# A change to a kernel

A Trainium2 kernel in Tile. Each change is traced through the code before it is run; then its result is given, and at the end why.

## The inputs

From the reference program:

~~~python
D_MODEL = 1024
BATCH = 1
SEQ = 512
DEPTH = 2
SC_WIDTH = D_MODEL // 2
SC_KERNEL = 3
MLA_HEADS = 8
MLA_NOPE = 64
MLA_ROPE = 32
MLA_V = 64
MLA_Q_RANK = 384
MLA_KV_RANK = 256
ROPE_BASE = 10000.0
Q_BLOCK = 128
IN_COLS = 3 * SC_WIDTH + MLA_Q_RANK + MLA_KV_RANK + MLA_ROPE
MIX_WIDTH = SC_WIDTH + MLA_HEADS * MLA_V
CONF_KERNEL = 31
CONF_WIDTH = D_MODEL
D_FF = 4 * D_MODEL
N_EVEN = (DEPTH + 1) // 2
N_ODD = DEPTH // 2
EPS = 1e-6
kernel_name = "hybrid_shortconv_mla_conformer_encoder"
_drawn_inputs = setup_inputs
def setup_inputs(seed: int = 0) -> dict:
    key = jax.random.key(seed)
    ks = jax.random.split(key, 24)
    def nrm(k, shape, fan_in):
        return jax.random.normal(k, shape, jnp.float32) * (fan_in ** -0.5)
    def gain(k, shape):
        return 1.0 + 0.05 * jax.random.normal(k, shape, jnp.float32)
    def bias(k, shape):
        return 0.02 * jax.random.normal(k, shape, jnp.float32)
    x = jax.random.normal(ks[0], (BATCH, SEQ, D_MODEL), jnp.float32)
    offsets = jax.random.randint(ks[1], (BATCH, 1), 0, SEQ, dtype=jnp.int32)
    positions = jnp.arange(SEQ, dtype=jnp.int32)[None, :] + offsets
    return {
        "x": x,
        "positions": positions,
        "sandwich_gains": gain(ks[2], (DEPTH, 4, D_MODEL)),
        "even_w_in": nrm(ks[3], (N_EVEN, D_MODEL, IN_COLS), D_MODEL),
        "even_sc_kernel": nrm(ks[4], (N_EVEN, SC_KERNEL, SC_WIDTH), SC_KERNEL),
        "even_q_norm": gain(ks[5], (N_EVEN, MLA_Q_RANK)),
        "even_w_uq": nrm(ks[6], (N_EVEN, MLA_Q_RANK, MLA_HEADS * (MLA_NOPE + MLA_ROPE)), MLA_Q_RANK),
        "even_kv_norm": gain(ks[7], (N_EVEN, MLA_KV_RANK)),
        "even_w_ukv": nrm(ks[8], (N_EVEN, MLA_KV_RANK, MLA_HEADS * (MLA_NOPE + MLA_V)), MLA_KV_RANK),
        "even_w_out": nrm(ks[9], (N_EVEN, MIX_WIDTH, D_MODEL), MIX_WIDTH),
        "odd_w_pw1": nrm(ks[10], (N_ODD, D_MODEL, 2 * CONF_WIDTH), D_MODEL),
        "odd_b_pw1": bias(ks[11], (N_ODD, 2 * CONF_WIDTH)),
        "odd_w_dw": nrm(ks[12], (N_ODD, CONF_KERNEL, CONF_WIDTH), CONF_KERNEL),
        "odd_b_dw": bias(ks[13], (N_ODD, CONF_WIDTH)),
        "odd_ln_g": gain(ks[14], (N_ODD, CONF_WIDTH)),
        "odd_ln_b": bias(ks[15], (N_ODD, CONF_WIDTH)),
        "odd_w_pw2": nrm(ks[16], (N_ODD, CONF_WIDTH, D_MODEL), CONF_WIDTH),
        "odd_b_pw2": bias(ks[17], (N_ODD, D_MODEL)),
        "mlp_w1": nrm(ks[18], (DEPTH, D_MODEL, D_FF), D_MODEL),
        "mlp_w2": nrm(ks[19], (DEPTH, D_FF, D_MODEL), D_FF),
    }
def setup_inputs(seed=0):
    import zlib
    import numpy as np
    out = dict(_drawn_inputs(seed))
    spreads = {}
    factors = {'even_q_norm': 8.0,
     'even_kv_norm': 8.0,
     'odd_b_pw1': 5.112,
     'odd_b_dw': 2.779,
     'odd_ln_b': 5.453,
     'odd_b_pw2': 3.38}
    for name, (base, spread) in spreads.items():
        noise = np.random.default_rng([zlib.crc32(name.encode()), seed]).standard_normal(out[name].shape)
        drawn = base * np.exp(spread * noise) if base else spread * noise
        out[name] = __import__('jax').numpy.asarray(drawn.astype(out[name].dtype))
    for name, factor in factors.items():
        out[name] = (out[name] * factor).astype(out[name].dtype)
    return out
~~~

## The kernel

This version passes the check below. Lines that stand in the diff are not repeated here, as marked.

~~~python
from contextlib import ExitStack
import numpy as np
import concourse.bass as bass
import concourse.tile as tile
from concourse import mybir
from concourse._compat import with_exitstack
F32 = mybir.dt.float32
F32R = mybir.dt.float32r
I32 = mybir.dt.int32
AF = mybir.ActivationFunctionType
ALU = mybir.AluOpType
AX = mybir.AxisListType
P = 128
T = 512
D = 1024
NC = D // P
NB = T // P
H = 8
NOPE = 64
ROPE = 32
EPS = 1e-6
SCALE = float((NOPE + ROPE) ** -0.5)
CK = 31
# ... lines 24 to 29 stand in the diff
C2 = float(np.float32(np.round((TWO_PI - C1) * 2.0**21) / 2.0**21))
C3 = float(np.float32(TWO_PI - C1 - C2))
PI_DOWN = 3.1415925
V_GAIN = 0
V_QN = V_GAIN + 64
V_KVN = V_QN + 3
V_SC = V_KVN + 2
V_BPW1 = V_SC + 12
V_BDW = V_BPW1 + 16
V_LNG = V_BDW + 8
V_LNB = V_LNG + 8
V_BPW2 = V_LNB + 8
V_DW = V_BPW2 + 8
NV = V_DW + 8 * CK
K_ID = 0
K_SEL = 128
K_ONE = 256
K_FREQ = 257
K_HALF = 258
K_A = 259
# ... lines 50 to 98 stand in the diff
        nc.scalar.activation(hi, src, AF.Copy, scale=1.0 if scale is None else scale)
        if scale is None:
            eng.tensor_tensor(out=lo, in0=src, in1=hi.bitcast(F32), op=ALU.subtract)
        else:
            nc.vector.scalar_tensor_tensor(
                out=lo, in0=src, scalar=scale, in1=hi.bitcast(F32), op0=ALU.mult, op1=ALU.subtract
            )
    def mm(acc, terms):
        n = len(terms)
        for i, ((sh, sl), (mh, ml)) in enumerate(terms):
# ... lines 109 to 236 stand in the diff
    )
    nc.vector.tensor_scalar(
        out=kk, in0=ang, scalar1=float(1.0 / TWO_PI), scalar2=MAGIC, op0=ALU.mult, op1=ALU.add
    )
    nc.vector.tensor_scalar(out=kk, in0=kk, scalar1=-MAGIC, scalar2=None, op0=ALU.add)
    for c in (C1, C2, C3):
        nc.vector.scalar_tensor_tensor(
            out=ang, in0=kk, scalar=-c, in1=ang, op0=ALU.mult, op1=ALU.add
        )
    nc.vector.tensor_scalar(
        out=ang, in0=ang, scalar1=-PI_DOWN, scalar2=PI_DOWN, op0=ALU.max, op1=ALU.min
    )
    nc.scalar.activation(kk, ang, AF.Sin, scale=kst[:, K_HALF : K_HALF + 1])
    nc.vector.tensor_scalar(
        out=z,
        in0=kk,
        scalar1=kst[:, K_A : K_A + 1],
        scalar2=kst[:, K_B : K_B + 1],
        op0=ALU.mult,
        op1=ALU.add,
    )
    nc.vector.tensor_tensor(out=z, in0=z, in1=kk, op=ALU.mult)
# ... lines 259 to 299 stand in the diff
        for k in (1, 2):
            nc.vector.scalar_tensor_tensor(
                out=v,
                in0=cx[:, k : k + T],
                scalar=col(V_SC + i * 3 + k),
                in1=v,
                op0=ALU.mult,
# ... lines 307 to 492 stand in the diff
        w.reshape(k // P, P, m // P, P).transpose(2, 1, 0, 3).reshape(m // P, P, k)
    )
def _cols(v):
    return np.ascontiguousarray(v.reshape(-1, P).T)
def _consts():
    half = ROPE // 2
    inv = (1.0 / np.power(np.float32(10000.0), np.arange(half, dtype=np.float32) / half)).astype(np.float32)
    k = np.zeros((P, NK), np.float32)
    k[:, K_ID : K_ID + P] = np.eye(P)
    for m in range(P):
        j, base = m % 32, (m // 64) * 64
        k[base + j, K_SEL + m] = 1.0
        k[base + 32 + j, K_SEL + m] = 1.0
    k[:, K_ONE] = 1.0
    for p in range(P):
        j, s = p % 32, (p // 32) % 2
        k[p, K_FREQ] = inv[j % half]
        if s == 0:
            k[p, K_HALF], k[p, K_A], k[p, K_B], k[p, K_C] = 0.5, -2.0, 0.0, 1.0
        else:
            k[p, K_HALF], k[p, K_A], k[p, K_B], k[p, K_C] = 1.0, 0.0, (-1.0 if j < half else 1.0), 0.0
    return k
def _pack(i):
    i = {n: np.asarray(v) for n, v in i.items()}
    half = ROPE // 2
    swap = np.r_[half:ROPE, 0:half]
    win = i["even_w_in"][0]
    b, c, x = (win[:, n * 512 : (n + 1) * 512] for n in range(3))
    lat = win[:, 1536:2176]
    kr = win[:, 2176:2208]
    kr2 = np.concatenate([kr, kr[:, swap]], axis=1)
    parts = [lat, kr2, kr2]
    for n in range(4):
        s = slice(n * P, (n + 1) * P)
        parts += [c[:, s], x[:, s], b[:, s]]
    uq = i["even_w_uq"][0].reshape(384, H, NOPE + ROPE)
    heads = []
    for h in range(H):
        nope, pe = uq[:, h, :NOPE], uq[:, h, NOPE:]
        rot = [pe, pe[:, swap]]
        heads += [nope] + rot if h % 2 == 0 else rot + [nope]
    ukv = i["even_w_ukv"][0].reshape(256, H, 128)
    wk = np.ascontiguousarray(ukv[:, :, :NOPE].reshape(256, 512))
    wv = ukv[:, :, NOPE:].reshape(2, P, 512).transpose(1, 0, 2).reshape(P, 1024)
    dw = i["odd_w_dw"][0]
    vecs = [
        _cols(i["sandwich_gains"]),
        _cols(i["even_q_norm"]),
        _cols(i["even_kv_norm"]),
        i["even_sc_kernel"][0].reshape(3, 4, P).transpose(2, 1, 0).reshape(P, 12),
        _cols(i["odd_b_pw1"]),
        _cols(i["odd_b_dw"]),
        _cols(i["odd_ln_g"]),
        _cols(i["odd_ln_b"]),
        _cols(i["odd_b_pw2"]),
        dw.reshape(CK, NC, P).transpose(2, 1, 0).reshape(P, NC * CK),
    ]
    w2 = i["mlp_w2"].reshape(2, 4, D, D)
    return {
        "xT": np.ascontiguousarray(i["x"][0].T),
        "positions": np.ascontiguousarray(i["positions"]),
        "consts": _consts(),
        "vecs": np.ascontiguousarray(np.concatenate(vecs, axis=1)),
        "win": _blocks(np.concatenate(parts, axis=1)),
        "wq": _blocks(np.concatenate(heads, axis=1)),
        "wk": _blocks(wk),
        "wv": np.ascontiguousarray(wv),
        "wout": _blocks(i["even_w_out"][0]),
        "pw1": _blocks(i["odd_w_pw1"][0]),
        "pw2": _blocks(i["odd_w_pw2"][0]),
        "w1": np.stack([_blocks(i["mlp_w1"][n]) for n in range(2)]),
        "w2": np.stack([np.stack([_blocks(w2[n, g]) for g in range(4)]) for n in range(2)]),
    }
def kernel(**inputs):
    import concourse.bacc as bacc
    from concourse.bass_utils import run_bass_kernel_spmd
    nc = bacc.Bacc("TRN2", target_bir_lowering=False, num_devices=1)
    arrays, args = {}, {}
    for name, v in _pack(inputs).items():
        arrays[f"in_{name}"] = v
        args[name] = nc.dram_tensor(
            f"in_{name}", v.shape, mybir.dt.from_np(v.dtype), kind="ExternalInput"
        ).ap()
    out = nc.dram_tensor("out_0", (D, T), F32, kind="ExternalOutput").ap()
    with tile.TileContext(nc) as tc:
        trunk(tc, args, out)
    r = run_bass_kernel_spmd(nc, [arrays], core_ids=[0])
    return np.ascontiguousarray(r.results[0]["out_0"].T)[None]
~~~

## The check

Each version is built for the chip and then run in the instruction-level simulator with its race detector on. The run must end, and the outputs must be finite and agree with the reference within bounds. A version can fail by a data race, a semaphore race, a deadlock, NaN or inf, wrong values, a read of memory that it has not written, or a refusal by the build. The simulator fills memory that was never written with NaN and refuses most reads of bytes that still belong to an earlier tile. Tile gives a tile its slot at its first write; tiles of one tag take their slots in the order in which the code first writes them, while other ready work may be reordered; a deadlock over slots is found when the kernel is built. The race detector takes semaphore waits and drains, with what follows from them, as order. Queue order serves between TensorE's matmuls and transposes, except in the row-tile case below; on another engine it does not order a compute instruction's write after an earlier compute instruction's read, whatever the distance. It also counts as data races, when nothing orders them, two engines on one PSUM bank and 32-partition quadrant, reads included; two matmuls from different row tiles of one tiling mode into one bank and quadrant; and two Pool instructions in which different Q7 cores both read or both write the same 16 partitions, the cores being counted from each operand's start partition. A wait on an engine's compute instruction covers its earlier compute instructions. Most reads of SBUF or PSUM bytes last written under another tensor's name are refused, padding included.

## Change 1, to the kernel above

~~~diff
--- before.py
+++ after.py
@@ -24,6 +24,12 @@
 HALO = CK // 2
 UW = T + 2 * HALO + 2
 STRIP = 1024
+N_W = 8
+N_RAW = 2
+CONV = [("pe", 0, 31), ("v", 1, 0, 240, 3), ("v", 2, 0, 240, 3), ("v", 1, 240, 512, 3), ("v", 2, 240, 512, 3), ("out", 0), ("pe", 3, 31), ("v", 4, 0, 512, 6), ("v", 5, 0, 512, 6), ("out", 3), ("pe", 7, 10), ("v", 6, 0, 256, 6), ("out", 7), ("v", 7, 0, 256, 4)]
+CONV_B = [("v", 6, 256, 512, 6), ("v", 7, 256, 512, 4)]
+CHAIN = {"sq": 3, "acc1": 2, "t": 2, "t2": 2}
+BANKS = {"S": 3, "pj": 2, "o": 1, "mi": 2}
 MAGIC = 12582912.0
 TWO_PI = 2.0 * np.pi
 C1 = 6.28125
@@ -50,49 +56,84 @@
 K_B = 260
 K_C = 261
 NK = 262
+class Seg:
+    def __init__(self, lo, hi, bw):
+        self.lo, self.hi, self.bw = lo, hi, bw
+        self.w, self.nb = hi - lo, (hi - lo) // bw
+    @property
+    def sl(self):
+        return slice(self.lo, self.hi)
+    def blocks(self):
+        return [(b, slice(self.lo + b * self.bw, self.lo + (b + 1) * self.bw)) for b in range(self.nb)]
+FULL = Seg(0, T, P)
+HALVES = (Seg(0, 256, P), Seg(256, T, P))
+class Win:
+    def __init__(self, t, lo=0):
+        self.t, self.lo = t, lo
+    def __getitem__(self, s):
+        return self.t[:, s.start - self.lo : s.stop - self.lo]
 @with_exitstack
 def trunk(ctx: ExitStack, tc: tile.TileContext, a, out: bass.AP):
     nc = tc.nc
     cp = ctx.enter_context(tc.tile_pool(name="cp", bufs=1))
     wp = ctx.enter_context(tc.tile_pool(name="wp", bufs=1))
     ap = ctx.enter_context(tc.tile_pool(name="ap", bufs=1))
-    sp = ctx.enter_context(tc.tile_pool(name="sp", bufs=4))
+    sp = ctx.enter_context(tc.tile_pool(name="sp", bufs=1))
     pp = ctx.enter_context(tc.tile_pool(name="pp", bufs=1, space=bass.MemoryType.PSUM))
     uid = [0]
-    def act(dt=F32, tag="act", bufs=62, w=T):
+    scope = {}
+    def new(pool, tag, bufs, w=T, dt=F32):
         uid[0] += 1
-        return ap.tile([P, w], dt, tag=tag, bufs=bufs, name=f"{tag}{uid[0]}")
-    def pair():
-        return act(F32R), act(F32R)
-    def ps(tag="mm", bufs=6):
-        uid[0] += 1
-        return pp.tile([P, T], F32, tag=tag, bufs=bufs, name=f"{tag}{uid[0]}")
+        return pool.tile([P, w], dt, tag=tag, bufs=bufs, name=f"{tag}{uid[0]}")
+    def phase(name, acc, **tags):
+        pool = tc.tile_pool(name=name, bufs=1, reuse_waits="tile")
+        scope.update(sb=pool.__enter__(), tags=tags, acc=acc, turn=0, raws=0, sum=nc.vector)
+        return pool
+    def tmp(kind, dt=F32):
+        if kind in CHAIN:
+            return new(ap, kind, CHAIN[kind], 256, dt)
+        tag, bufs, w = scope["tags"][kind]
+        return new(scope["sb"], tag, bufs, w, dt)
+    def ps(tag):
+        return new(pp, tag, BANKS[tag])
+    def accum():
+        scope["turn"] += 1
+        return ps(scope["acc"][scope["turn"] % len(scope["acc"])])
     def misc():
-        return ps("mi", 2)
+        return ps("mi")
+    def xt():
+        return new(ap, "x", NC)
+    def ht(dt=F32):
+        return new(ap, "h", 2 * NC, dt=dt)
+    def mt(dt=F32):
+        return new(ap, "m", NC, dt=dt)
+    def hpair():
+        return Win(ht(F32R)), Win(ht(F32R))
     def small(w=NB):
-        uid[0] += 1
-        return sp.tile([P, w], F32, tag=f"s{w}", bufs=24, name=f"s{uid[0]}")
+        return new(sp, f"s{w}", 16, w)
     kst = cp.tile([P, NK], F32, name="kst")
     vec = cp.tile([P, NV], F32, name="vec")
-    nc.sync.dma_start(kst, a["consts"])
     ident = kst[:, K_ID : K_ID + P]
     sel = kst[:, K_SEL : K_SEL + P]
     one = kst[:, K_ONE : K_ONE + 1]
     def col(i, n=1):
         return vec[:, i : i + n]
-    def load_x():
-        xs = [act() for _ in range(NC)]
-        for j in range(NC):
-            nc.scalar.dma_start(xs[j], a["xT"][j * P : (j + 1) * P, :])
-        return xs
-    def strip(src, n=STRIP):
-        uid[0] += 1
-        raw = wp.tile([P, n], F32, tag="raw", bufs=3, name=f"raw{uid[0]}")
-        hi = wp.tile([P, n], F32R, tag="whi", bufs=6, name=f"whi{uid[0]}")
-        lo = wp.tile([P, n], F32R, tag="wlo", bufs=6, name=f"wlo{uid[0]}")
+    def load_x(t, j):
+        nc.sync.dma_start(t.t, a["xT"][j * P : (j + 1) * P, :])
+    def strip(src, eng=None, pool=None, extra=None):
+        n = src.shape[-1]
+        pool, pre, bufs = (wp, "w", N_W) if extra is None else (scope["sb"], "e", extra)
+        scope["raws"] += 1
+        more = scope["tags"].get("raw")
+        if more and scope["raws"] % (N_RAW + more[1]) < more[1]:
+            raw = tmp("raw")[:, :n]
+        else:
+            raw = new(wp, "raw", N_RAW, STRIP)[:, :n]
+        hi = new(pool, pre + "hi", bufs, STRIP, F32R)[:, :n]
+        lo = new(pool, pre + "lo", bufs, STRIP, F32R)[:, :n]
         nc.sync.dma_start(raw, src)
         nc.scalar.activation(hi, raw, AF.Copy)
-        nc.gpsimd.tensor_tensor(out=lo, in0=raw, in1=hi.bitcast(F32), op=ALU.subtract)
+        (eng or nc.gpsimd).tensor_tensor(out=lo, in0=raw, in1=hi.bitcast(F32), op=ALU.subtract)
         return hi, lo
     def split(dst, src, eng, scale=None):
         hi, lo = dst
@@ -109,128 +150,178 @@
             nc.tensor.matmul(acc, sh, mh, start=i == 0, stop=False)
             nc.tensor.matmul(acc, sh, ml, start=False, stop=False)
             nc.tensor.matmul(acc, sl, mh, start=False, stop=i == n - 1)
-    def linear(w, xs, cols=P):
-        acc = ps()
+    def linear(w, xs, seg=FULL, acc=None):
+        acc = (accum() if acc is None else acc)[:, seg.sl]
         wh, wl = w
         mm(
             acc,
             [
-                ((wh[:, k * cols : k * cols + P], wl[:, k * cols : k * cols + P]), xs[k])
-                for k in range(len(xs))
+                (
+                    (wh[:, k * P : k * P + P], wl[:, k * P : k * P + P]),
+                    (x[0][seg.sl], x[1][seg.sl]),
+                )
+                for k, x in enumerate(xs)
             ],
         )
         return acc
-    def tsum(parts):
-        s = misc()
-        for b in range(NB):
-            for i, q in enumerate(parts):
-                nc.tensor.matmul(
-                    s[:, b : b + 1],
-                    q[:, b * P : (b + 1) * P],
-                    one,
-                    start=i == 0,
-                    stop=i == len(parts) - 1,
-                )
-        return s
     class Sum:
-        def __init__(self, n):
-            self.n, self.i, self.acc, self.last = n, 0, None, None
-        def add(self, t):
+        def __init__(self, n, seg, eng=None):
+            self.n, self.seg, self.eng = n, seg, eng or scope["sum"]
+            self.parts, self.i, self.own = [], 0, False
+        def add(self, t, own=False):
             self.i += 1
-            if self.i == self.n and self.n > 1:
-                self.last = t
-            elif self.acc is None:
-                self.acc = t
+            if self.i == 1 or self.i == self.n:
+                self.parts.append(t)
+                self.own = own
             else:
-                nc.gpsimd.tensor_tensor(out=self.acc, in0=self.acc, in1=t, op=ALU.add)
+                acc = self.parts[0]
+                dst = acc if self.own else tmp("acc1" if self.seg.w <= 256 else "acc1f")[:, : self.seg.w]
+                self.eng.tensor_tensor(out=dst, in0=acc, in1=t, op=ALU.add)
+                self.parts[0], self.own = dst, True
         def square(self, src):
-            t = act()
+            first = self.i == 0 and self.n > 1
+            t = tmp(("acc1" if first else "sq") + ("" if self.seg.w <= 256 else "f"))[:, : self.seg.w]
             nc.scalar.activation(t, src, AF.Square)
-            self.add(t)
+            self.add(t, first)
         def done(self):
-            return tsum([self.acc] + ([self.last] if self.last is not None else []))
+            s, bw = misc(), self.seg.bw
+            for b in range(self.seg.nb):
+                for i, q in enumerate(self.parts):
+                    nc.tensor.matmul(
+                        s[:bw, b : b + 1],
+                        q[:, b * bw : (b + 1) * bw],
+                        one,
+                        start=i == 0,
+                        stop=i == len(self.parts) - 1,
+                    )
+            return s[:bw, : self.seg.nb]
     def rstd(s, d):
-        v, r, q, o = small(), small(), small(), small()
+        bw, nb = s.shape
+        v, r, q = (small()[:bw, :nb] for _ in range(3))
         nc.vector.tensor_scalar(
-            out=v, in0=s[:, :NB], scalar1=1.0 / d, scalar2=EPS, op0=ALU.mult, op1=ALU.add
-        )
-        nc.scalar.activation(r, v, AF.Sqrt)
-        nc.vector.reciprocal(r, r)
-        nc.vector.tensor_tensor(out=q, in0=r, in1=r, op=ALU.mult)
-        nc.vector.tensor_tensor(out=q, in0=q, in1=v, op=ALU.mult)
-        nc.vector.tensor_scalar(out=q, in0=q, scalar1=-0.5, scalar2=1.5, op0=ALU.mult, op1=ALU.add)
-        nc.vector.tensor_tensor(out=o, in0=r, in1=q, op=ALU.mult)
-        return o
-    def spread(r):
-        o = misc()
-        for b in range(NB):
+            out=v, in0=s, scalar1=1.0 / d, scalar2=EPS, op0=ALU.mult, op1=ALU.add
+        )
+        nc.vector.tensor_scalar(
+            out=r.bitcast(I32), in0=v.bitcast(I32), scalar1=-0.5, scalar2=float(0x5F3759DF),
+            op0=ALU.mult, op1=ALU.add,
+        )
+        for _ in range(3):
+            nc.vector.scalar_tensor_tensor(
+                out=q, in0=r, scalar=-0.5, in1=r, op0=ALU.mult, op1=ALU.mult
+            )
+            nc.vector.tensor_tensor(out=q, in0=q, in1=v, op=ALU.mult)
+            nc.vector.scalar_tensor_tensor(
+                out=r, in0=q, scalar=1.5, in1=r, op0=ALU.add, op1=ALU.mult
+            )
+        return r
+    def spread(r, seg=FULL):
+        o, bw = misc(), seg.bw
+        for b, sl in seg.blocks():
             nc.tensor.matmul(
-                o[:, b * P : (b + 1) * P],
-                r[:, b : b + 1].to_broadcast([P, P]),
-                ident,
+                o[:, sl],
+                r[:, b : b + 1].to_broadcast([bw, P]),
+                ident[:bw, :bw],
                 start=True,
                 stop=True,
             )
-        return o
-    def spread_sb(r):
-        o = spread(r)
-        t = act()
-        nc.scalar.activation(t, o, AF.Copy)
-        return t
-    def residual(xs, ms, s, gain):
-        bc = spread(rstd(s, D))
-        for j in range(NC):
-            t = act()
-            nc.vector.tensor_tensor(out=t, in0=ms[j], in1=bc, op=ALU.mult)
-            nc.vector.scalar_tensor_tensor(
-                out=xs[j], in0=t, scalar=col(gain + j), in1=xs[j], op0=ALU.mult, op1=ALU.add
-            )
-    def pre(xs, gain):
-        hs, s = [], Sum(NC)
-        for j in range(NC):
-            h = pair()
-            split(h, xs[j], nc.vector, col(gain + j))
-            hs.append(h)
-        for j in range(NC):
-            s.square(xs[j])
-        return hs, s
+        return o[:, seg.sl]
     def gains(layer, n):
         return V_GAIN + (layer * 4 + n) * NC
-    def mlp(xs, layer):
-        hs, s = pre(xs, gains(layer, 2))
-        R = None
-        ms = [act() for _ in range(NC)]
-        ssum = Sum(NC)
-        G = 4
+    def residual(xs, ms, s, gain, seg):
+        bc = spread(rstd(s, D), seg)
+        for j in range(NC):
+            t = tmp("t")[:, : seg.w]
+            nc.vector.tensor_tensor(out=t, in0=ms[j][seg.sl], in1=bc, op=ALU.mult)
+            nc.vector.scalar_tensor_tensor(
+                out=xs[j][seg.sl], in0=t, scalar=col(gain + j), in1=xs[j][seg.sl],
+                op0=ALU.mult, op1=ALU.add,
+            )
+    def prenorm(xs, gain, hs, seg):
+        s = Sum(NC, seg)
+        for j in range(NC):
+            s.square(xs[j][seg.sl])
+        bc = spread(rstd(s.done(), D), seg)
+        for j in range(NC):
+            t = tmp("t2")[:, : seg.w]
+            nc.vector.scalar_tensor_tensor(
+                out=t, in0=xs[j][seg.sl], scalar=col(gain + j), in1=bc, op0=ALU.mult, op1=ALU.mult
+            )
+            split((hs[j][0][seg.sl], hs[j][1][seg.sl]), t, nc.vector)
+    def boundary(layer, n, ssum, seg, ms, hs):
+        residual(xs, ms, ssum.done(), gains(layer, n), seg)
+        prenorm(xs, gains(layer, 2) if n == 1 else gains(layer + 1, 0), hs, seg)
+    G = 4
+    def w1_strip(layer, g, m, **kw):
+        return strip(a["w1"][layer, g * NC + m], **kw)
+    def w2_strip(layer, g, m, **kw):
+        return strip(a["w2"][layer, g, m], **kw)
+    def up(w, hs, dst, seg):
+        acc = linear(w, hs, seg)
+        y = tmp("y")[:, : seg.w]
+        nc.scalar.activation(y, acc, AF.Relu)
+        nc.vector.scalar_tensor_tensor(
+            out=y, in0=acc, scalar=0.0, in1=y, op0=ALU.max, op1=ALU.mult
+        )
+        split((dst[0][seg.sl], dst[1][seg.sl]), y, nc.vector)
+    def down(w, hid, m, seg, first, ssum=None):
+        acc = linear(w, hid, seg)
+        if first:
+            nc.scalar.activation(m[seg.sl], acc, AF.Copy)
+        else:
+            nc.vector.tensor_tensor(out=m[seg.sl], in0=acc, in1=m[seg.sl], op=ALU.add)
+        if ssum is not None:
+            ssum.square(m[seg.sl])
+    MLP = dict(acc=["S", "pj", "S", "pj", "S", "o"], hid=("hid", 2 * NC, T), y=("y", 3, T))
+    def hids():
+        return [(Win(tmp("hid", F32R)), Win(tmp("hid", F32R))) for _ in range(NC)]
+    def mlp(layer, hs, ms, post):
         for g in range(G):
-            hid = []
+            hid = hids()
+            if g == 0:
+                ws = [w1_strip(layer, g, m) for m in range(NC)]
+                for seg in HALVES:
+                    for m in range(NC):
+                        up(ws[m], hs, hid[m], seg)
+            else:
+                for m in range(NC):
+                    up(w1_strip(layer, g, m), hs, hid[m], FULL)
+            if g < G - 1:
+                for m in range(NC):
+                    down(w2_strip(layer, g, m), hid, ms[m], FULL, g == 0)
+        ws = [w2_strip(layer, G - 1, m, extra=2 if m < 2 else None) for m in range(NC)]
+        for seg in HALVES:
+            ssum = Sum(NC, seg)
             for m in range(NC):
-                acc = linear(strip(a["w1"][layer, g * NC + m]), hs)
-                if R is None:
-                    R = spread_sb(rstd(s.done(), D))
-                y = act()
-                nc.vector.tensor_tensor(out=y, in0=acc, in1=R, op=ALU.mult)
-                nc.vector.scalar_tensor_tensor(
-                    out=y, in0=y, scalar=0.0, in1=y, op0=ALU.max, op1=ALU.mult
-                )
-                h = pair()
-                split(h, y, nc.gpsimd)
-                hid.append(h)
-            for m in range(NC):
-                acc = linear(strip(a["w2"][layer, g, m]), hid)
-                if g == 0:
-                    nc.scalar.activation(ms[m], acc, AF.Copy)
-                else:
-                    nc.vector.tensor_tensor(out=ms[m], in0=acc, in1=ms[m], op=ALU.add)
-                if g == G - 1:
-                    ssum.square(ms[m])
-        residual(xs, ms, ssum.done(), gains(layer, 3))
-    xs = load_x()
-    nc.sync.dma_start(vec, a["vecs"])
-    hs, s0 = pre(xs, gains(0, 0))
-    posi = act(I32)
+                down(ws[m], hid, ms[m], seg, False, ssum)
+            post(ssum, seg)
+    ph = phase(
+        "m0",
+        acc=["S", "pj", "S", "pj", "S"],
+        ycat=("ycat", 4 * NB, T), sqf=("ycat", 4 * NB, T), acc1f=("ycat", 4 * NB, T),
+        pt=("pt", 4, 2 * T), pr=("pr", 4, T + 2), tq=("tq", 1, T),
+    )
+    warm = small(1)
+    nc.vector.memset(warm, 0.0)
+    nc.scalar.activation(warm, warm, AF.Copy)
+    nc.sync.dma_start(vec[:, :V_QN], a["vecs"][:, :V_QN])
+    xs = [Win(xt()) for _ in range(NC)]
+    hs = [hpair() for _ in range(NC)]
+    def split_x(j):
+        load_x(xs[j], j)
+        split((hs[j][0].t, hs[j][1].t), xs[j].t, nc.vector, col(gains(0, 0) + j))
+    win = []
+    for chunks in ((0, 1), (2, 3, 4), (5, 6, 7)):
+        win.append(strip(a["win"][len(win)]))
+        for j in chunks:
+            split_x(j)
+    nc.sync.dma_start(kst, a["consts"])
+    nc.sync.dma_start(vec[:, V_QN:], a["vecs"][:, V_QN:])
+    s0 = Sum(NC, FULL, nc.vector)
+    for j in range(NC):
+        s0.square(xs[j].t)
+    posi = tmp("ycat", I32)
     nc.scalar.dma_start(posi, a["positions"].to_broadcast([P, T]))
-    ang, kk, z = act(), act(), act()
+    ang, kk, z = tmp("ycat"), tmp("ycat"), xt()
     nc.vector.tensor_copy(ang, posi)
     nc.vector.tensor_scalar(
         out=ang, in0=ang, scalar1=kst[:, K_FREQ : K_FREQ + 1], scalar2=None, op0=ALU.mult
@@ -259,41 +350,49 @@
     nc.vector.tensor_scalar(
         out=z, in0=z, scalar1=kst[:, K_C : K_C + 1], scalar2=None, op0=ALU.add
     )
+    def spread_sb(r):
+        t = xt()
+        nc.scalar.activation(t, spread(r), AF.Copy)
+        return t
     R0 = spread_sb(rstd(s0.done(), D))
-    def latent(m0, n, gain):
-        lat, ss = [], Sum(n)
+    def latent(m0, n, gain, slot):
+        lat, ss = [], Sum(n, FULL)
         for j in range(n):
-            acc = linear(strip(a["win"][m0 + j]), hs)
-            t = act()
+            acc = linear(win[m0 + j] if m0 + j < len(win) else strip(a["win"][m0 + j]), hs)
+            t = tmp("ycat")
             nc.vector.tensor_tensor(out=t, in0=acc, in1=R0, op=ALU.mult)
             ss.square(t)
-            h = pair()
-            split(h, t, nc.vector, col(gain + j))
+            h = slot(), slot()
+            split((h[0].t, h[1].t), t, nc.vector, col(gain + j))
             lat.append(h)
-        return lat, ss
-    ql, sq = latent(0, 3, V_QN)
-    kvl, skv = latent(3, 2, V_KVN)
+        return lat, rstd(ss.done(), n * P)
+    ql, rq_c = latent(0, 3, V_QN, lambda: Win(new(ap, "x", NC, dt=F32R)))
+    kvl, rkv_c = latent(3, 2, V_KVN, lambda: Win(mt(F32R)))
     acc = linear(strip(a["win"][5]), hs)
-    tk, zr = act(), act()
+    tk, zr = tmp("ycat"), tmp("ycat")
     nc.vector.tensor_tensor(out=zr, in0=z, in1=R0, op=ALU.mult)
     nc.vector.tensor_tensor(out=tk, in0=acc, in1=zr, op=ALU.mult)
-    kpe_ps = misc()
-    nc.tensor.matmul(kpe_ps, sel, tk, start=True, stop=True)
-    kpe = pair()
-    split(kpe, kpe_ps, nc.vector)
+    kpe = misc()
+    nc.tensor.matmul(kpe, sel, tk, start=True, stop=True)
+    K = [(mt(F32R), mt(F32R)), (mt(F32R), mt(F32R))]
+    for par in range(2):
+        pr = slice(64 - 64 * par, 128 - 64 * par)
+        split((K[par][0][pr, :], K[par][1][pr, :]), kpe[pr, :], nc.vector)
+    def ypair():
+        return Win(tmp("ycat", F32R)), Win(tmp("ycat", F32R))
     ya = []
     for i in range(4):
         accc = linear(strip(a["win"][6 + 3 * i]), hs)
-        tcg = act()
+        tcg = tmp("pr")[:, :T]
         nc.vector.tensor_tensor(out=tcg, in0=accc, in1=R0, op=ALU.mult)
         accx = linear(strip(a["win"][7 + 3 * i]), hs)
-        cx = act(tag="cx", bufs=2, w=T + 2)
+        cx = tmp("pr")
         nc.gpsimd.memset(cx[:, 0:1], 0.0)
         nc.gpsimd.memset(cx[:, T + 1 : T + 2], 0.0)
-        tx = act()
+        tx = tmp("tq")
         nc.vector.tensor_tensor(out=tx, in0=accx, in1=R0, op=ALU.mult)
         nc.gpsimd.tensor_tensor(out=cx[:, 1 : T + 1], in0=tx, in1=tcg, op=ALU.mult)
-        v = act()
+        v = tmp("pr")[:, :T]
         nc.vector.tensor_scalar(
             out=v, in0=cx[:, 0:T], scalar1=col(V_SC + i * 3), scalar2=None, op0=ALU.mult
         )
@@ -307,186 +406,247 @@
                 op1=ALU.add,
             )
         accb = linear(strip(a["win"][8 + 3 * i]), hs)
-        tb = act()
+        tb = tmp("pr")[:, :T]
         nc.vector.tensor_tensor(out=tb, in0=accb, in1=R0, op=ALU.mult)
         nc.gpsimd.tensor_tensor(out=v, in0=v, in1=tb, op=ALU.mult)
-        h = pair()
-        split(h, v, nc.gpsimd)
+        h = ypair()
+        split((h[0].t, h[1].t), v, nc.gpsimd)
         ya.append(h)
-    rq = spread(rstd(sq.done(), 384))
-    TE, TO = act(), act()
+    rq = spread(rq_c)
+    TE, TO = ht(), ht()
     nc.scalar.activation(TE[0:64, :], rq[0:64, :], AF.Copy)
     nc.scalar.activation(TO[64:128, :], rq[64:128, :], AF.Copy)
     nc.vector.tensor_tensor(out=TE[64:128, :], in0=rq[64:128, :], in1=z[64:128, :], op=ALU.mult)
     nc.vector.tensor_tensor(out=TO[0:64, :], in0=rq[0:64, :], in1=z[0:64, :], op=ALU.mult)
-    rkv_c = rstd(skv.done(), 256)
     rkv = spread_sb(rkv_c)
     wv = strip(a["wv"])
     V = []
     for b in range(NB):
-        acc = ps()
+        acc = ps("S")
         mm(
             acc,
             [
                 (
-                    tuple(t[:, b * P : (b + 1) * P] for t in kvl[k]),
+                    tuple(t.t[:, b * P : (b + 1) * P] for t in kvl[k]),
                     tuple(t[:, k * T : (k + 1) * T] for t in wv),
                 )
                 for k in range(2)
             ],
         )
-        h = pair()
+        h = ht(F32R), ht(F32R)
         split(h, acc, nc.vector, rkv_c[:, b : b + 1])
         V.append(h)
+    Qs = [(ht(F32R), ht(F32R)) for _ in range(2)]
     yb = []
     for p in range(H // 2):
-        acc = linear(strip(a["wk"][p], 2 * P), kvl)
-        tkn = act()
+        acc = linear(strip(a["wk"][p]), kvl, acc=ps("pj"))
+        tkn = ht()
         nc.vector.tensor_tensor(out=tkn, in0=acc, in1=rkv, op=ALU.mult)
-        yt = pair()
+        yt = ypair()
         for par in range(2):
             h = 2 * p + par
             nr = slice(64 * par, 64 * par + 64)
-            pr = slice(64 - 64 * par, 128 - 64 * par)
-            K = pair()
-            nc.scalar.activation(K[0][nr, :], tkn[nr, :], AF.Copy)
-            nc.vector.tensor_tensor(
-                out=K[1][nr, :], in0=tkn[nr, :], in1=K[0][nr, :].bitcast(F32), op=ALU.subtract
-            )
-            nc.sync.dma_start(K[0][pr, :].bitcast(F32), kpe[0][pr, :].bitcast(F32))
-            nc.sync.dma_start(K[1][pr, :].bitcast(F32), kpe[1][pr, :].bitcast(F32))
-            acc = linear(strip(a["wq"][h], 3 * P), ql)
-            tq = act()
+            Kh, Q = K[par], Qs[par]
+            split((Kh[0][nr, :], Kh[1][nr, :]), tkn[nr, :], nc.vector if p == 0 else nc.gpsimd)
+            acc = linear(strip(a["wq"][h]), ql, acc=ps("pj"))
+            tq = tmp("tq")
             nc.vector.tensor_tensor(out=tq, in0=acc, in1=(TE, TO)[par], op=ALU.mult)
-            Q = pair()
-            split(Q, tq, nc.gpsimd)
-            pth, ptl = (
-                [act(F32R) for _ in range(NB)],
-                [act(F32R) for _ in range(NB)],
-            )
-            for b in range(NB):
-                S = ps()
-                mm(S, [(tuple(t[:, b * P : (b + 1) * P] for t in Q), K)])
-                mx, sm = small(1), small(1)
-                nc.vector.reduce_max(out=mx, in_=S, axis=AX.X)
-                nc.vector.tensor_scalar(out=mx, in0=mx, scalar1=-SCALE, scalar2=None, op0=ALU.mult)
-                pr_ = act()
-                nc.scalar.activation(pr_, S, AF.Exp, bias=mx, scale=SCALE, accum_out=sm)
-                nc.vector.reciprocal(sm, sm)
-                nc.vector.tensor_scalar(out=pr_, in0=pr_, scalar1=sm, scalar2=None, op0=ALU.mult)
-                tp = misc()
-                for kb in range(NB):
-                    nc.tensor.transpose(
-                        tp[:, kb * P : (kb + 1) * P], pr_[:, kb * P : (kb + 1) * P], ident
+            split(Q, tq, nc.vector if h == 0 else nc.gpsimd)
+            for seg in HALVES:
+                PT = [tmp("pt", F32R).rearrange("p (k q) -> p k q", k=NB) for _ in range(2)]
+                for b in range(seg.lo // P, seg.hi // P):
+                    S = ps("S")
+                    mm(S, [(tuple(t[:, b * P : (b + 1) * P] for t in Q), Kh)])
+                    mx, sm = small(1), small(1)
+                    nc.vector.reduce_max(out=mx, in_=S, axis=AX.X)
+                    nc.vector.tensor_scalar(
+                        out=mx, in0=mx, scalar1=-SCALE, scalar2=None, op0=ALU.mult
                     )
-                for kb in range(NB):
-                    bs = slice(b * P, (b + 1) * P)
-                    ks = slice(kb * P, (kb + 1) * P)
-                    nc.scalar.activation(pth[kb][:, bs], tp[:, ks], AF.Copy)
-                    nc.vector.tensor_tensor(
-                        out=ptl[kb][:, bs],
-                        in0=tp[:, ks],
-                        in1=pth[kb][:, bs].bitcast(F32),
-                        op=ALU.subtract,
+                    pr_ = tmp("pr")[:, :T]
+                    nc.scalar.activation(pr_, S, AF.Exp, bias=mx, scale=SCALE, accum_out=sm)
+                    nc.vector.reciprocal(sm, sm)
+                    nc.vector.tensor_scalar(
+                        out=pr_, in0=pr_, scalar1=sm, scalar2=None, op0=ALU.mult
                     )
-            o = ps()
-            mm(
-                o,
-                [
-                    (tuple(t[:, p * P : (p + 1) * P] for t in V[kb]), (pth[kb], ptl[kb]))
-                    for kb in range(NB)
-                ],
-            )
-            nc.scalar.activation(yt[0][nr, :], o[nr, :], AF.Copy)
-            nc.vector.tensor_tensor(
-                out=yt[1][nr, :], in0=o[nr, :], in1=yt[0][nr, :].bitcast(F32), op=ALU.subtract
-            )
+                    tp = misc()
+                    for kb in range(NB):
+                        nc.tensor.transpose(
+                            tp[:, kb * P : (kb + 1) * P], pr_[:, kb * P : (kb + 1) * P], ident
+                        )
+                    o = b * P - seg.lo
+                    dst = tuple(t[:, :, o : o + P] for t in PT)
+                    split(dst, tp.rearrange("p (k q) -> p k q", k=NB), nc.vector)
+                o = ps("o")[:, seg.sl]
+                mm(
+                    o,
+                    [
+                        (
+                            tuple(t[:, p * P : (p + 1) * P] for t in V[kb]),
+                            tuple(t[:, kb, :] for t in PT),
+                        )
+                        for kb in range(NB)
+                    ],
+                )
+                split((yt[0].t[nr, seg.sl], yt[1].t[nr, seg.sl]), o[nr, :], nc.vector)
         yb.append(yt)
     ycat = ya + yb
-    ms, ssum = [], Sum(NC)
-    for m in range(NC):
-        acc = linear(strip(a["wout"][m]), ycat)
-        t = act()
-        nc.scalar.activation(t, acc, AF.Copy)
-        ssum.square(t)
-        ms.append(t)
-    xs = load_x()
-    residual(xs, ms, ssum.done(), gains(0, 1))
-    mlp(xs, 0)
-    hs, s = pre(xs, gains(1, 0))
-    R = None
-    vs, vsum = [], Sum(NC)
-    for c in range(NC):
-        acca = linear(strip(a["pw1"][c]), hs)
-        accg = linear(strip(a["pw1"][NC + c]), hs)
-        if R is None:
-            R = spread_sb(rstd(s.done(), D))
-        ta, tg = act(), act()
-        nc.vector.tensor_tensor(out=ta, in0=acca, in1=R, op=ALU.mult)
-        nc.vector.tensor_tensor(out=tg, in0=accg, in1=R, op=ALU.mult)
-        nc.scalar.activation(tg, tg, AF.Sigmoid, bias=col(V_BPW1 + NC + c))
-        u = act(tag="u", bufs=4, w=UW)
-        nc.gpsimd.memset(u[:, 0:HALO], 0.0)
-        nc.gpsimd.memset(u[:, HALO + T : UW], 0.0)
+    ws = [strip(a["wout"][m]) for m in range(NC)]
+    ms = [Win(mt()) for _ in range(NC)]
+    xs = [Win(xt()) for _ in range(NC)]
+    for j in range(NC):
+        load_x(xs[j], j)
+    hs = [hpair() for _ in range(NC)]
+    for seg in HALVES:
+        ssum = Sum(NC, seg)
+        for m in range(NC):
+            down(ws[m], ycat, ms[m], seg, True, ssum)
+        boundary(0, 1, ssum, seg, ms, hs)
+    ph.__exit__(None, None, None)
+    ph = phase("m1", **MLP)
+    ms = [Win(mt()) for _ in range(NC)]
+    hs2 = [hpair() for _ in range(NC)]
+    mlp(0, hs, ms, lambda ssum, seg: boundary(0, 3, ssum, seg, ms, hs2))
+    hs = hs2
+    ph.__exit__(None, None, None)
+    ph = phase(
+        "m2",
+        acc=["S"],
+        u=("u", NC, UW), us=("us", 2, UW), sg=("sg", 2, UW), prod=("prod", 4, UW),
+        pacc=("pacc", 2, UW), raw=("raw2", 3, STRIP), dg=("dg", 12, P), wr=("wr", 1, NC * CK),
+    )
+    taps = vec[:, V_DW : V_DW + NC * CK]
+    taps_hi, taps_lo = tmp("wr", F32R), cp.tile([P, NC * CK], F32, name="taps_lo")
+    split((taps_hi, taps_lo), taps, nc.vector)
+    us = [tmp("u") for _ in range(NC)]
+    def glu(c, wa, wg, seg):
+        u = us[c]
+        acca = linear(wa, hs, seg)
+        accg = linear(wg, hs, seg)
+        tg = tmp("sg")[:, : seg.w]
+        nc.scalar.activation(tg, accg, AF.Sigmoid, bias=col(V_BPW1 + NC + c))
+        if seg.lo == 0:
+            nc.gpsimd.memset(u[:, 0:HALO], 0.0)
+            nc.gpsimd.memset(u[:, HALO + T : UW], 0.0)
         nc.vector.scalar_tensor_tensor(
-            out=u[:, HALO : HALO + T],
-            in0=ta,
+            out=u[:, HALO + seg.lo : HALO + seg.hi],
+            in0=acca,
             scalar=col(V_BPW1 + c),
             in1=tg,
             op0=ALU.add,
             op1=ALU.mult,
         )
-        cv = ps()
-        v = act()
+    ws = [(strip(a["pw1"][c]), strip(a["pw1"][NC + c])) for c in range(4)]
+    for seg in HALVES:
+        for c in range(4):
+            glu(c, *ws[c], seg)
+    for c in range(4, NC):
+        glu(c, strip(a["pw1"][c]), strip(a["pw1"][NC + c]), FULL)
+    def conv_pe(c, n):
+        cv = ps("o")
+        uh, ul = tmp("us", F32R), tmp("us", F32R)
+        split((uh, ul), us[c], nc.vector)
+        terms = []
+        for k in range(n):
+            i = c * CK + k
+            dh, dl = tmp("dg", F32R), tmp("dg", F32R)
+            nc.scalar.activation(dh, ident, AF.Copy, scale=col(V_DW + i))
+            nc.gpsimd.tensor_scalar(
+                out=dl, in0=ident, scalar1=taps_lo[:, i : i + 1], scalar2=0.0,
+                op0=ALU.mult, op1=ALU.add,
+            )
+            terms.append(((dh, dl), (uh[:, k : k + T], ul[:, k : k + T])))
+        mm(cv, terms)
+        return cv, n
+    def conv_out(c, cv, n):
+        acc = vs[c] if n == CK else tmp("pacc")[:, :T]
+        nc.scalar.activation(acc, cv, AF.Identity, bias=col(V_BDW + c))
+        return acc, n
+    def conv(c, lo, hi, n_pool, acc=None, k0=0):
+        def tap(k):
+            return us[c][:, lo + k : hi + k], col(V_DW + c * CK + k)
+        cv = ps("pj")[:, : hi - lo]
+        if acc is not None:
+            acc = acc[:, lo:hi]
+        ks = list(range(k0, CK))
+        for k in ks[:n_pool]:
+            src, wk = tap(k)
+            if acc is None:
+                acc = tmp("pacc")[:, : hi - lo]
+                nc.scalar.activation(acc, src, AF.Identity, scale=wk, bias=col(V_BDW + c))
+            else:
+                t = tmp("prod")[:, : hi - lo]
+                nc.scalar.activation(t, src, AF.Copy, scale=wk)
+                nc.gpsimd.tensor_tensor(out=acc, in0=acc, in1=t, op=ALU.add)
+        for i, k in enumerate(ks[n_pool:]):
+            src, wk = tap(k)
+            if i == 0:
+                nc.vector.tensor_scalar(out=cv, in0=src, scalar1=wk, scalar2=None, op0=ALU.mult)
+            else:
+                nc.vector.scalar_tensor_tensor(
+                    out=cv, in0=src, scalar=wk, in1=cv, op0=ALU.mult, op1=ALU.add
+                )
+        nc.vector.tensor_tensor(out=vs[c][:, lo:hi], in0=cv, in1=acc, op=ALU.add)
+    vs = [mt() for _ in range(NC)]
+    on_pe = {}
+    def convolve(steps):
+        for step, c, *args in steps:
+            if step == "pe":
+                on_pe[c] = conv_pe(c, *args)
+            elif step == "out":
+                on_pe[c] = conv_out(c, *on_pe[c])
+            else:
+                conv(c, *args, *on_pe.get(c, ()))
+    slots = ["u"] * NC + ["us", "sg", "prod", "pacc"] * 2
+    sl = [Win(tmp(kind, F32R)) for kind in slots]
+    sl = list(zip(sl[:NC], sl[NC:]))
+    ms = [Win(mt()) for _ in range(NC)]
+    hs2 = [hpair() for _ in range(NC)]
+    ws = [strip(a["pw2"][m]) for m in range(NC)]
+    def layer_norm(seg):
+        vsum = Sum(NC, seg, nc.gpsimd)
+        for c in range(NC):
+            vsum.add(vs[c][:, seg.sl])
+        mu = small()[: seg.bw, : seg.nb]
         nc.vector.tensor_scalar(
-            out=cv,
-            in0=u[:, 0:T],
-            scalar1=col(V_DW + c * CK),
-            scalar2=col(V_BDW + c),
-            op0=ALU.mult,
-            op1=ALU.add,
-        )
-        for k in range(1, CK):
-            nc.vector.scalar_tensor_tensor(
-                out=cv if k < CK - 1 else v,
-                in0=u[:, k : k + T],
-                scalar=col(V_DW + c * CK + k),
-                in1=cv,
-                op0=ALU.mult,
-                op1=ALU.add,
-            )
-        vs.append(v)
-        vc = act()
-        nc.gpsimd.tensor_copy(vc, v)
-        vsum.add(vc)
-    mu = small()
-    nc.vector.tensor_scalar(
-        out=mu, in0=vsum.done()[:, :NB], scalar1=1.0 / D, scalar2=None, op0=ALU.mult
-    )
-    mub = spread(mu)
-    s2 = Sum(NC)
-    for c in range(NC):
-        nc.vector.tensor_tensor(out=vs[c], in0=vs[c], in1=mub, op=ALU.subtract)
-        s2.square(vs[c])
-    rb = spread(rstd(s2.done(), D))
-    sl = []
-    for c in range(NC):
-        nc.vector.tensor_tensor(out=vs[c], in0=vs[c], in1=rb, op=ALU.mult)
-        nc.scalar.activation(vs[c], vs[c], AF.Silu, bias=col(V_LNB + c), scale=col(V_LNG + c))
-        h = pair()
-        split(h, vs[c], nc.vector)
-        sl.append(h)
-    ms, ssum = [], Sum(NC)
-    for m in range(NC):
-        acc = linear(strip(a["pw2"][m]), sl)
-        t = act()
-        nc.scalar.activation(t, acc, AF.Identity, bias=col(V_BPW2 + m))
-        ssum.square(t)
-        ms.append(t)
-    residual(xs, ms, ssum.done(), gains(1, 1))
-    mlp(xs, 1)
-    for j in range(NC):
-        nc.sync.dma_start(out[j * P : (j + 1) * P, :], xs[j])
+            out=mu, in0=vsum.done(), scalar1=1.0 / D, scalar2=None, op0=ALU.mult
+        )
+        mub = spread(mu, seg)
+        s2 = Sum(NC, seg)
+        for c in range(NC):
+            v = vs[c][:, seg.sl]
+            nc.vector.tensor_tensor(out=v, in0=v, in1=mub, op=ALU.subtract)
+            s2.square(v)
+        rb = spread(rstd(s2.done(), D), seg)
+        for c in range(NC):
+            v = vs[c][:, seg.sl]
+            nc.vector.tensor_tensor(out=v, in0=v, in1=rb, op=ALU.mult)
+            nc.scalar.activation(v, v, AF.Silu, bias=col(V_LNB + c), scale=col(V_LNG + c))
+            split((sl[c][0][seg.sl], sl[c][1][seg.sl]), v, nc.vector)
+    def pw2(seg):
+        ssum = Sum(NC, seg)
+        for m in range(NC):
+            acc = linear(ws[m], sl, seg)
+            nc.scalar.activation(ms[m][seg.sl], acc, AF.Identity, bias=col(V_BPW2 + m))
+            ssum.square(ms[m][seg.sl])
+        return ssum
+    A, B = HALVES
+    convolve(CONV)
+    layer_norm(A)
+    convolve(CONV_B)
+    scope["acc"] = ["S", "pj", "S", "pj", "S", "o"]
+    sum_a = pw2(A)
+    layer_norm(B)
+    boundary(1, 1, sum_a, A, ms, hs2)
+    boundary(1, 1, pw2(B), B, ms, hs2)
+    ph.__exit__(None, None, None)
+    ph = phase("m3", **MLP)
+    ms2 = [Win(mt()) for _ in range(NC)]
+    def finish(ssum, seg):
+        residual(xs, ms2, ssum.done(), gains(1, 3), seg)
+        for j in range(NC):
+            nc.sync.dma_start(out[j * P : (j + 1) * P, seg.sl], xs[j][seg.sl])
+    mlp(1, hs2, ms2, finish)
+    ph.__exit__(None, None, None)
 def _blocks(w):
     k, m = w.shape
     return np.ascontiguousarray(
~~~

### Trace

1. Hunks in diff order.
- Constants: `N_W = 8`, `N_RAW = 2`, `CONV`, `CONV_B`, `CHAIN`, `BANKS` (S 3, pj 2, o 1, mi 2).
- Helpers: `Seg`, `Win`, phase pools, tags `x` (8), `h` (16), `m` (8); `strip` on `whi`/`wlo` (8), `ehi`/`elo`, `raw`, `raw2`.
- `linear`, `Sum`, `rstd` (I32 seed, three Newton steps), `spread`, `prenorm`, `mlp` by halves; phase m0.
- Latents on tags `x` and `m`; `K` filled by `split` in place of DMA; short conv on `pr` (4), `tq` (1).
- Attention by halves on `pt` (4); conformer phase m2 with `u`, `us`, `sg`, `prod`, `pacc`, `dg`, `wr`; `conv_pe`, `conv_out`, `conv`; `finish`.

2. Space. PSUM: 3+2+1+2 = 8 banks of 2 KiB, exactly the 8 present. Persistent SBUF per partition in bytes: `kst` 1056, `vec` 377×4 → 1536, `taps_lo` 992, `raw` 8192, `whi`+`wlo` 65536, `x`+`h`+`m` 65536, CHAIN 9×1024 = 9216, `s1`/`s4` 1024; total 153088.
- m0: 32768+16384+4×2080+2048 = 59520, total 212608.
- m1/m3: 32768+6144+16384 = 55296, total 208384.
- m2: `UW` = 544, 18×2176 = 39168, `raw2` 12288, `dg` 6144, `wr` 992; 58592, total 211680.
The Trainium skill, "SBUF — State Buffer", leaves about 208 KiB usable, about 212,800 bytes. m0 fits by about 200 bytes if padding is 32 bytes; the margin is thin, yet positive.

3. Tag `x`, 8 slots. `xs` fill all 8 and are read only by `split_x` and `s0.square`, so they free. Then `z`, `R0`, six `ql` tiles make 8. `rkv` is the ninth and needs `z` or `R0` freed. `R0` is last read in the short conv, `z` by `TE`/`TO`; neither needs `rkv`. No cycle. The second `xs` loads wait on `ql`, `rkv`, done after head 7.

4. Tag `h`, 16 slots. `hs` hold 16 until `win[17]`. Then `TE`, `TO`, 8 `V`, `tkn`, 4 `Qs` make 15; each `tkn` dies within its `p`. Later `hs2` is first written in `boundary(0,3,A)`, after the last `up` of g=3 has read `hs`. In m2 `hs2` is written after all `glu`. These close.

5. Tag `m`, m0: four `kvl` plus four `K` make 8. `ms[m]` are written in `down` after attention ends. `K[0]` gets rope rows 64:128 and nope rows 0:64, `K[1]` the reverse; this matches `pr` and `nr`, and `Kh` is fully written before `mm(S, ...)`.

6. `ycat`, 16 slots: `s0` uses one `acc1f` and seven `sqf`; with `posi`, `ang`, `kk` that is 11, all short-lived. Final holders are `ya` 8 and `yb` 8 = 16. `pr`, 4 slots: `tcg`, `cx`, `v`, `tb` per trip, and each trip releases its own. `pt`: two per segment, 4 slots.

7. PSUM halves. `spread` writes `o[:, sl]` with `start=True` per block and nothing accumulates. `Sum.done` opens one group per column, finishing each before the next. The Trainium skill, "PSUM — Partial Sum Buffer", says a first matmul clears bits and keeps data, so earlier columns survive. `tp` is read by ScalarE then VectorE, chained through `hi`. In `up`, VectorE reads `acc` after `y` from ScalarE.

8. `rstd`. The seed is `0x5F3759DF − 0.5·bits(v)` in fp32 arithmetic, with rounding near 128 units of 2^31, negligible against the seed's few-percent error. Each step gives q = −0.5·r²·v, r = (q+1.5)·r. Three steps reach fp32 accuracy. `up` gives max(acc,0)·relu(acc) = relu², and `hs` is now already normalised in `prenorm`.

9. Strips in m2. `ws` for `pw1` takes 8 `whi` slots for c=0..3, freed after segment B's `glu`; c=4..7 follow. `pw2` strips take all 8 after those. In `mlp`, g=3's `up` strips free, then 2 `e` plus 6 `w` strips fit.

10. Convolution coverage. c0: PE 31 taps, `conv_out` to `vs[0]`. c1, c2: 0:240 and 240:512. c3 as c0. c4, c5: 0:512. c6: 0:256, then 256:512 in `CONV_B`. c7: PE taps 0..9 into a `pacc` with bias, then `k0=10`, 4 pool taps, 17 vector taps, on both halves. The taps' reads end at 512+30 = 542 < 544, with halos set by `memset`. Coverage is complete.

11. `pacc`, 2 slots. c7's `acc` lives to the last step of `CONV_B`; c6's first `acc` frees at its add, so c6's second takes that slot. The convolution itself closes.

12. Does `sl` fit beside the convolution? `slots = ["u"] * NC + ["us", "sg", "prod", "pacc"] * 2`, so hi tiles are on `u` and lo tiles for c=0..7 are `us, sg, prod, pacc, us, sg, prod, pacc`. First writes come in `layer_norm(A)`, which the code places before `convolve(CONV_B)`.
- `sl[3]` lo on `pacc`: slots hold c6's first `acc` (free) and c7's `acc` (live). It takes the free one and keeps it until `pw2(B)`.
- `sl[7]` lo needs the other slot, held by c7's `acc`, freed only after `("v", 7, 256, 512, 4)`.
- `("v", 6, 256, 512, 6)` runs `acc = tmp("pacc")`. By tag order its first write follows that of `sl[7]` lo. Both slots then belong to `sl[3]` and `sl[7]`, freed only after `pw2(B)`, which needs `layer_norm(B)`, which reads `vs[6][:, 256:512]`, written by this very step. This is a cycle.

13. The same on `u`, 8 slots. `sl[0..5]` hi take the slots of `us[0..5]`. `sl[6]` hi needs `us[6]` or `us[7]` released. `us[7]` is released after c7's second half, which allocates `prod` tiles behind `sl[2]`, `sl[6]` lo in tag order; `split` writes lo after hi, so `sl[6]` lo waits on `sl[6]` hi. `us[6]` release needs c6's second half, stuck on `pacc`. So `sl[6]` hi waits on `us[7]`, whose `prod` tiles wait on `sl[6]` lo, which waits on `sl[6]` hi. A second cycle, independent of scheduling.

14. Tag `m` in m2, briefly. `vs` hold all 8 slots until `layer_norm(B)`. `pw2(A)` first writes `ms[m]` on the same tag and so waits for that; `layer_norm(B)` allocates `acc1`, `sq` and `mi` tiles that follow `pw2(A)`'s `ssum.square` tiles in tag order: `acc1` in `vsum.add` comes after the `acc1` of `sum_a`, whose write reads `ms[0]`. So `ms[0]` waits on `vs`, `vs` on `vsum`, `vsum` on `ms[0]`. A third cycle.

15. Weighing. Steps 12 to 14 give three slot cycles that follow from the tag order of first writes and hold on every schedule; a deadlock over slots is found at the build, ahead of any simulated race or value. The only rival is a space refusal, with m0 about 200 bytes under the limit, possible but not shown. The forecast is a deadlock in phase m2.

Verdict before the run: it deadlocks (chance of passing: 6 in 100).

### Result

The version deadlocked.

~~~text
DeadlockException: Deadlock detected!
Tile whi1651_8633 (needed by I-8636, InstActivation from kernel.py::135) is waiting for a slot of tag 'whi' of pool 'wp' (bufs=8); all of that tag's slots are held by whi1261_6738, whi1264_6744, whi1267_6750, whi1270_6756, whi1273_6762, whi1276_6768, whi1279_6774, whi1282_6780.
Tile raw1656_8644 (needed by I-8647, InstDMACopy from kernel.py::134) is waiting for a slot of tag 'raw' of pool 'wp' (bufs=2); all of that tag's slots are held by raw1650_8632, raw1653_8638.
Tile pj1509_7799 (needed by I-7800, InstMatmult from kernel.py::150) is waiting for a slot of tag 'pj' of pool 'pp' (bufs=2); all of that tag's slots are held by pj1497_7724, pj1504_7768.
Tile u1226_6703 (needed by I-7718, InstActivation from kernel.py::140) is waiting for a slot of tag 'u' of pool 'm2' (bufs=8); all of that tag's slots are held by u1126_5939, u1127_5940, u1220_6697, u1221_6698, u1222_6699, u1223_6700, u1224_6701, u1225_6702.
Tile S1523_8001 (needed by I-8002, InstMatmult from kernel.py::150) is waiting for a slot of tag 'S' of pool 'pp' (bufs=3); all of that tag's slots are held by S1511_7827, S1515_7885, S1519_7943.
If the tiles on a line above must be live at the same time, raise bufs= for their tag or give some of them another tag.
  line 737, in kernel: with tile.TileContext(nc) as tc:
~~~

## Trying a fix

Step 13, with 12 and 14, found it: `u1226` is `sl[6]` hi; `u1126`, `u1127` are `us[6]`, `us[7]`; `u1220` to `u1225` are `sl[0..5]`. Repair: write `CONV_B` before `layer_norm(A)`, and let `ms` reuse `vs`, whose A halves are already spent.

~~~diff
--- before.py
+++ after.py
@@ -600,5 +600,5 @@
     sl = [Win(tmp(kind, F32R)) for kind in slots]
     sl = list(zip(sl[:NC], sl[NC:]))
-    ms = [Win(mt()) for _ in range(NC)]
+    ms = [Win(v) for v in vs]
     hs2 = [hpair() for _ in range(NC)]
     ws = [strip(a["pw2"][m]) for m in range(NC)]
@@ -632,6 +632,6 @@
     A, B = HALVES
     convolve(CONV)
+    convolve(CONV_B)
     layer_norm(A)
-    convolve(CONV_B)
     scope["acc"] = ["S", "pj", "S", "pj", "S", "o"]
     sum_a = pw2(A)
~~~

The convolution's last `pacc`, `prod` and `us` uses now precede every `sl` write, so tag order points one way. `ms` needs no `m` slot, so `pw2(A)` can fill A halves before `layer_norm(B)` reads B halves. No space is added, and two `acc1` and three `sq` slots still suffice. The remaining risk is a race or wrong value never simulated so far, such as the Pool split of `K` from partition 64. Chance of passing: 66 in 100.

The patched version passed the check.

The pass confirms that the two hunks together remove the deadlock; neither ran alone, so the `m` cycle was not shown separately, and the patched version was not run on a chip. The patch cures the fault. It gives up writing `layer_norm(A)` ahead of `CONV_B`. Moving `sl` to other tags in `slots` could remove only the cycles of steps 12 and 13; that of step 14 would stay. Tag `h` is idle only until `hs2` takes its 16 slots, first written in `boundary(1, 1, sum_a, A, ms, hs2)`, while `sl` is read until `pw2(B)`.

## Why change 1 failed

Tile assigns a slot at first write, in code order within a tag, so at least one current holder must be able to finish without the tile that waits for its slot. `slots` put `sl` on the convolution's own tags, and `layer_norm(A)` wrote it before `CONV_B`. Before the change, `sl` came from `act` with 62 slots, and the whole convolution was written before the layer norm. `ms` stood on tag `m` behind `vs`, which makes the cycle of step 14.

On a chip. The build stops while the instructions are being ordered, so no program exists and nothing reaches a chip.

The trace in hindsight. Steps 12 and 13 decided it, and the message's line on tag `u` matches step 13. The message lists neither the `pacc` cycle of step 12 nor the `m` cycle of step 14; the code shows both, and the patched version has neither.

Step 14 slips in one detail: it lists `mi` among the tags on which `layer_norm(B)` queues behind the squares of `pw2(A)`, but `pw2(A)` writes no `mi` tile. The cycle it gives runs over `acc1` and stands. Step 3 slips as well: once `z` and `R0` are both freed, six `ql` tiles and `rkv` leave one slot of tag `x`, so the first of the second `xs` loads need not wait for them.

The thin margin of step 2 rested on an assumed 32-byte padding; the patched version has the same pools, so space sufficed.

To carry over. When a tile is placed on a tag whose slots are all held by earlier tiles, check that every use of at least one of those holders can finish without this tile, without a tile queued behind it on its tag, and without anything that waits for one of these. Interleaving half-segment phases, as with `layer_norm(A)` before `CONV_B`, is one place where such a cycle can form.
